# A change to a kernel

A Trainium2 kernel in raw Bass. Each change is traced through the code before it is run; then its result is given, and at the end why.

## The inputs

From the reference program:

~~~python
D_MODEL = 1024
BATCH = 1
SEQ = 1024
DEPTH = 1
N_MEM = 256
HEAD_DIM = 64
N_DIL_HEADS = 8
N_FOX_HEADS = 8
DIL_WIDTH = N_DIL_HEADS * HEAD_DIM
FOX_WIDTH = N_FOX_HEADS * HEAD_DIM
MIX_WIDTH = DIL_WIDTH + FOX_WIDTH
IN_WIDTH = 3 * DIL_WIDTH + 3 * FOX_WIDTH + N_FOX_HEADS
DIL_CONFIGS = ((128, 1), (512, 4), (2048, 16))
BLOCK = 128
N_XATTN_HEADS = 4
XATTN_HEAD_DIM = D_MODEL // N_XATTN_HEADS
D_FF = 4 * D_MODEL
EPS = 1e-6
NEG = -1e30
kernel_name = "hybrid_dilated_fox_block"
_drawn_inputs = setup_inputs
def setup_inputs(seed: int = 0) -> dict:
    key = jax.random.key(seed)
    ks = jax.random.split(key, 16)
    f32 = jnp.float32
    def w(k, shape):
        return jax.random.normal(k, shape, f32) * shape[0] ** -0.5
    def gain(k):
        return 1.0 + 0.05 * jax.random.normal(k, (D_MODEL,), f32)
    return {
        "x": jax.random.normal(ks[0], (BATCH, SEQ, D_MODEL), f32),
        "mem": jax.random.normal(ks[1], (BATCH, N_MEM, D_MODEL), f32),
        "g_mix": gain(ks[2]),
        "w_in": w(ks[3], (D_MODEL, IN_WIDTH)),
        "b_forget": 0.1 * jax.random.normal(ks[4], (N_FOX_HEADS,), f32),
        "w_out": w(ks[5], (MIX_WIDTH, D_MODEL)),
        "g_xattn": gain(ks[6]),
        "g_mem": gain(ks[7]),
        "w_xq": w(ks[8], (D_MODEL, N_XATTN_HEADS * XATTN_HEAD_DIM)),
        "w_xk": w(ks[9], (D_MODEL, N_XATTN_HEADS * XATTN_HEAD_DIM)),
        "w_xv": w(ks[10], (D_MODEL, N_XATTN_HEADS * XATTN_HEAD_DIM)),
        "w_xo": w(ks[11], (N_XATTN_HEADS * XATTN_HEAD_DIM, D_MODEL)),
        "g_mlp": gain(ks[12]),
        "w_up": w(ks[13], (D_MODEL, D_FF)),
        "w_down": w(ks[14], (D_FF, D_MODEL)),
        "g_final": gain(ks[15]),
    }
def setup_inputs(seed=0):
    import zlib
    import numpy as np
    out = dict(_drawn_inputs(seed))
    spreads = {}
    factors = {'b_forget': 2.707, 'g_xattn': 8.0, 'g_mem': 7.854, 'g_mlp': 6.335}
    for name, (base, spread) in spreads.items():
        noise = np.random.default_rng([zlib.crc32(name.encode()), seed]).standard_normal(out[name].shape)
        drawn = base * np.exp(spread * noise) if base else spread * noise
        out[name] = __import__('jax').numpy.asarray(drawn.astype(out[name].dtype))
    for name, factor in factors.items():
        out[name] = (out[name] * factor).astype(out[name].dtype)
    return out
~~~

## The kernel

This version passes the check below. Parts that the changes do not touch are left out, as marked.

~~~python
import math
from contextlib import ExitStack
import numpy as np
import concourse.bass as bass
from concourse import mybir
P = 128
T = 1024
D = 1024
KT = D // P
TT = T // P
HALF = 512
N_MEM = 256
MT = N_MEM // P
HEAD = 64
PAIRS = 8
STEPS = 16
X_HEADS = 4
D_FF = 4096
GROUPS = D_FF // HALF
# ... lines 20 to 30 left out
S_BLOCKS = 11
def gaps():
    room = []
    for u in range(STEPS):
        n, n1 = KEY_BLOCKS[u], KEY_BLOCKS[(u + 1) % STEPS]
        first = 1.0 + 0.15 * n
# ... lines 37 to 89 left out
def hybrid_layer(nc, x, mem, g_mix, w_in, b_forget, w_out, g_xattn, g_mem, w_xq, w_xk, w_xv, w_xo,
                 g_mlp, w_up, w_down, g_final, ident_c, masks_c, bias_c, out):
    f32, f32r = mybir.dt.float32, mybir.dt.float32r
    ALU, ACT, AX = mybir.AluOpType, mybir.ActivationFunctionType, mybir.AxisListType
    x_t = x[0].rearrange("(t p) d -> t p d", p=P)
    out_t = out[0].rearrange("(t p) d -> t p d", p=P)
    mem_t = mem[0].rearrange("(t p) d -> t p d", p=P)
    def k_rows(w):
# ... lines 98 to 103 stand in the diff
        return nc.alloc_sbuf_tensor_at(name, shape, dt, offset=base + int(kb * KB))
    act_hi = at("act_hi", [P, KT, T], f32r, 0)
    act_lo = at("act_lo", [P, KT, T], f32r, 32)
    X = at("X", [P, TT, D], f32, 64)
    ident = at("ident", [P, P], f32, 96)
    row_max = at("row_max", [P, 2], f32, 96.5)
    row_sum = at("row_sum", [P, 2], f32, 96.5625)
    sum_sq = at("sum_sq", [P, 2], f32, 96.625)
# ... lines 112 to 123 left out
    w_hi = [at(f"w_hi{i}", [P, 1024], f32r, kb) for i, kb in enumerate(slot_kb)]
    w_lo = [at(f"w_lo{i}", [P, 1024], f32r, kb + 4) for i, kb in enumerate(slot_kb)]
    raw = [at(f"raw{i}", [P, 1024], f32, 122 + 4 * i) for i in range(2)]
# ... lines 127 to 133 left out
    S = at("S", [P, S_BLOCKS * P], f32, 202)
# ... lines 135 to 149 left out
    c_gain = at("c_gain", [P, D], f32, 182)
    x_hn = [at(f"x_hn{i}", [P, D], f32, kb) for i, kb in enumerate((186, 202))]
    x_gain = at("x_gain", [P, D], f32, 198)
    m_gain = at("m_gain", [P, D], f32, 186)
    m_in = at("m_in", [P, D], f32, 130)
    mT_hi = at("mT_hi", [P, KT, N_MEM], f32r, 190)
    mT_lo = at("mT_lo", [P, KT, N_MEM], f32r, 198)
    kx = at("kx", [P, KT, N_MEM], f32, 150)
    vx = at("vx", [P, MT, D], f32, 98)
    vxT = at("vxT", [P, 2, N_MEM], f32, 130)
# ... lines 160 to 170 stand in the diff
        psS = [ctx.enter_context(nc.psum_tensor(f"psS{i}", [P, 1024], f32)) for i in range(2)]
        psG = [ctx.enter_context(nc.psum_tensor(f"psG{i}", [P, HALF], f32)) for i in range(2)]
        psO = ctx.enter_context(nc.psum_tensor("psO", [P, 2, HALF], f32))
        psX = [psS[0][:], psS[1][:], psO[:].rearrange("p a n -> p (a n)")]
        consts_loaded = sem("consts_loaded")
        b_loaded = sem("b_loaded")
        bias_stored = sem("bias_stored")
        gain_loaded = [sem(f"gain_loaded{i}") for i in range(5)]
# ... lines 179 to 194 left out
        lo_done = sem("lo_done")
        tile_done = sem("tile_done")
        tile_out = sem("tile_out")
# ... lines 198 to 213 left out
        n_sq = sem("n_sq")
# ... lines 215 to 219 left out
        n_hi = sem("n_hi")
        n_lo = sem("n_lo")
        sx_done = sem("sx_done")
        sx_max = sem("sx_max")
        sx_neg = sem("sx_neg")
        sx_exp = sem("sx_exp")
        sx_inv = sem("sx_inv")
        sx_norm = sem("sx_norm")
# ... lines 228 to 235 stand in the diff
        def S_of(u):
            n = KEY_BLOCKS[u % STEPS]
            first = 0 if u % 2 == 0 else S_BLOCKS - n
            return S[:, first * P:(first + n) * P]
        QK_COUNT = {j: n + 1 for n, j in enumerate(j for j, (chunk, _) in enumerate(PAIR_TILES) if chunk != V_)}
        LAST = len(PAIR_TILES) - 1
        SPLIT_AT = {("T", 2): 1, ("PV", 6): 2, ("PV", 13): 3}
        B_BLOCKS = 3 * PAIRS
# ... lines 244 to 247 left out
        OUT_SLOTS = (3, 4, 5, 6, 0, 1, 2, 7)
        XO_SLOTS = (3, 4, 2, 1, 0, 5, 6, 7)
        X_SLOTS = (3, 4)
        MLP_SLOTS = XO_SLOTS
        LAST_COL = (PAIRS - 1) * P
        Y_PARTS = 2 * TT + 2
        OUT_STEPS = (1, 4, 7, 10)
        def raw_of(m):
            if m < 8:
                i = (0, 0, 0, 0, 1, 0, 1, 0)[m]
                return i, (1, 2, 3, 4, 1, 5, 2, 6)[m]
            return m % 2, m // 2 + (3 if m % 2 == 0 else -1)
        N_M, N_C, N_X, N_F = TT, TT + MT, 2 * TT + MT, 3 * TT + MT
        C_OUT, C_XK, C_XV, C_XQ, C_XO, C_MLP = 0, 8, 16, 24, 32, 40
        G_OUT = B_TILES
        G_XK = G_OUT + 2 * TT
        G_XV = G_XK + KT
        G_XQ = G_XV + 2 * KT
# ... lines 266 to 272 stand in the diff
                n = 4 - part
                return psG[part][:, 0:n * P].rearrange("p (k t) -> p k t", t=P), slice(4 * part, 4 * part + n), slice(t * P, (t + 1) * P)
            i = e - 2 * TT
            return psS[i][:, 0:HALF], PAIRS - 1, slice(i * HALF, (i + 1) * HALF)
        block = ctx.enter_context(nc.Block())
        def pair_cols(w, p, j):
            c = (p // 4) * 3 * HALF + {V_: 2, Q_: 0, K_: 1}[j] * HALF + (p % 4) * P
            return w[:, :, c:c + P]
        @block.sync
        def _(sp):
            def gain(i, dst, g):
                sp.dma_start(dst[:], g.rearrange("(a d) -> a d", a=1).to_broadcast([P, D])).then_inc(gain_loaded[i], 16)
            def raw_pair(p, j, col=None):
                src = w_in_k[:, :, bass.ds(col, P)] if col is not None else pair_cols(w_in_k, p, j)
                if not isinstance(p, int) or 3 * p + j:
                    sp.wait_ge(lo_done, p * 3 + j)
                    sp.sem_inc(raw_gate, 1)
                sp.dma_start(raw[0][:].rearrange("p (k n) -> p k n", n=P), src).then_inc(rawB, 16)
            def bias(heads, par):
                for h, head in enumerate(heads):
                    for side, dst in ((0, qb_), (1, klb)):
                        rows4 = bias_rows[bass.ds(head, 1), 4 * side:4 * side + 4, :].rearrange("o r n -> (o r) n")
                        sp.dma_start(dst[par][h][HEAD:HEAD + 4, :].bitcast(f32), rows4).then_inc(bias_loaded[par], 16)
            def raw_block(m, i, src, shape):
                sp.wait_ge(lo_done, m + (B_BLOCKS - 1))
                sp.dma_start(shape(raw[i]), src).then_inc(rawC[i], 16)
            for t in range(TT):
# ... lines 300 to 302 left out
                sp.dma_start(X[:, t, :], x_t[t]).then_inc(x_loaded[t], 16)
# ... lines 304 to 321 left out
            def pair_loads(it, p, par):
# ... lines 323 to 331 left out
                if not static:
                    raw_pair(p + 2, V_, v_col)
                    raw_pair(p + 2, Q_, ((p + 2) // 4) * 1024 + (p + 2) * P)
                    if par == 1:
                        sp.wait_ge(max_done, p * 16 + 16)
                        sp.dma_start(mask[:], masks_c[bass.ds(turn, 1), :, :].rearrange("o p n -> (o p) n")).then_inc(mask_loaded, 16)
# ... lines 338 to 343 left out
            def rows(r):
                return r[:].rearrange("p (k n) -> p k n", n=HALF)
            def cols(r):
                return r[:].rearrange("p (k n) -> p k n", n=P)
            def out_block(m):
                if m == 4:
                    sp.wait_ge(pv_done, PAIRS * STEPS)
                else:
                    before = max([n for n in range(m) if raw_of(n)[0] == raw_of(m)[0]], default=-1)
                    sp.wait_ge(lo_done, B_BLOCKS + before + 1)
                sp.dma_start(rows(raw[raw_of(m)[0]]), two_rows(w_out_k, m // 4, m % 4)).then_inc(rawC[raw_of(m)[0]], 16)
            out_block(0)
            for t in range(TT):
                sp.wait_ge(yt_done, 2 * t + 2)
                sp.dma_start(X[:, t, 0:LAST_COL], x_t[t][:, 0:LAST_COL]).then_inc(x_loaded[t], 16)
# ... lines 359 to 362 left out
            for i in range(2):
                sp.wait_ge(yt_done, 2 * TT + i + 1)
                for t in range(4 * i, 4 * i + 4):
                    sp.dma_start(X[:, t, LAST_COL:D], x_t[t][:, LAST_COL:D]).then_inc(x_rest[i], 16)
# ... lines 367 to 372 left out
            sp.dma_start(m_in[:], mem_t[1]).then_inc(m_loaded[1], 16)
            for first, w in ((C_XK, w_xk_k), (C_XV, w_xv_k), (C_XQ, w_xq_k)):
                with sp.Fori(0, 4) as c:
                    for i in range(2):
                        raw_block(c * 2 + (first + i), i, w[:, :, bass.ds(c * 256 + i * P, P)], cols)
            for m in range(8):
                raw_block(C_XO + m, m % 2, two_rows(w_xo_k, m // 4, m % 4), rows)
                if m == 5:
# ... lines 381 to 398 stand in the diff
                n = len(parts)
                for k, (sh, sl, mh, ml) in enumerate(parts):
                    nc.tensor.matmul(dst, sh, mh, start=(k == 0), stop=False)
                    nc.tensor.matmul(dst, sh, ml, start=False, stop=False)
                    mm = nc.tensor.matmul(dst, sl, mh, start=False, stop=(k == n - 1))
                return mm
            def col_block(slot_hi, slot_lo, k):
                return slot_hi[:, k * P:(k + 1) * P], slot_lo[:, k * P:(k + 1) * P]
            def proj(j, chunk, half, r0, r1, slots):
                for r in range(r0, r1):
                    k, part = divmod(r, 3)
                    hi, lo = col_block(*slots[chunk], k)
# ... lines 411 to 413 left out
                    mm = nc.tensor.matmul(psG[j % 2][:], a, b, start=(r == 0), stop=(r == 23))
                    if r == 23:
                        mm.then_inc(tile_done, 1)
            def scores(par, h, qb, u):
                n = (qb + 1) * P
                rows_q = slice(qb * P, (qb + 1) * P)
                for c in range(0, n, HALF):
                    dst = psS[u % 2][:, c:min(n, c + HALF)]
                    keys = slice(c, min(n, c + HALF))
                    nc.tensor.matmul(dst, qhl[par][h][:, rows_q], khh[par][h][:, keys], start=True, stop=False)
                    mm = nc.tensor.matmul(dst, qb_[par][h][:, rows_q], klb[par][h][:, keys], start=False, stop=True)
                mm.then_inc(qk_done, 1)
            def v_transposes(i, region):
                for b in range(4):
                    c = (4 * i + b) * P
                    mm = nc.tensor.transpose(psS[region][:, HALF + b * P:HALF + (b + 1) * P], vT[:, c:c + P], ident[:])
                mm.then_inc(vt_done, 1)
            def norm_tr(n, src):
# ... lines 432 to 434 left out
                for k in range(KT):
                    mm = nc.tensor.transpose(psS[n % 2][:, k * P:(k + 1) * P], src[:, k * P:(k + 1) * P], ident[:])
                mm.then_inc(n_tr, 1)
# ... lines 438 to 461 left out
            def out_product(t, r):
                k, part = divmod(r, 3)
                tok, cs = slice(t * P, (t + 1) * P), slice((k % 2) * HALF, (k % 2 + 1) * HALF)
                hi, lo = w_hi[OUT_SLOTS[k // 2]][:, cs], w_lo[OUT_SLOTS[k // 2]][:, cs]
# ... lines 466 to 474 left out
            def pair_pe(p, par, has_next):
                for ev in pair_steps(has_next):
                    kind, u = ev[0], ev[1]
                    h, qb = STEP[u % STEPS]
                    if kind == "T":
                        pe.wait_ge(exp_done, p * 16 + (u + 1))
                        for b in range(qb + 1):
                            mm = nc.tensor.transpose(psS[u % 2][:, b * P:(b + 1) * P], S_of(u)[:, b * P:(b + 1) * P], ident[:])
# ... lines 483 to 572 left out
            for t in range(TT):
# ... lines 574 to 579 left out
                for r in range(Y_PRODUCTS if t < 2 else 0, PRODUCTS):
                    mm = out_product(t, r)
# ... lines 582 to 600 left out
            def xv_step(c, i, last):
# ... lines 602 to 607 left out
                for b in range(MT):
                    mm = nc.tensor.transpose(psO[:, i, b * P:(b + 1) * P], vxT[:, i, b * P:(b + 1) * P], ident[:])
# ... lines 610 to 619 left out
            def q_tile(i, half, bank):
                tok = slice(half * HALF, (half + 1) * HALF)
                split_products(psG[bank][:], [(*col_block(w_hi[X_SLOTS[i]], w_lo[X_SLOTS[i]], k), act_hi[:, k, tok], act_lo[:, k, tok])
                                              for k in range(KT)]).then_inc(tile_done, 1)
            with pe.Fori(0, 3) as c:
                for i in range(2):
                    pe.wait_ge(lo_done, c * 2 + (B_BLOCKS + C_XQ + i + 1))
                    for half in range(2):
                        pe.wait_ge(tile_out, c * 4 + (G_XQ + 2 * i + half - 1))
                        q_tile(i, half, half)
            for n, (i, half) in enumerate(Q_LAST[:3]):
                pe.wait_ge(lo_done, B_BLOCKS + C_XQ + 7 + i)
                pe.wait_ge(tile_out, G_XQ + 11 + n)
                q_tile(i, half, n % 2)
            def x_scores(t):
                if t == 0:
                    pe.wait_ge(tile_out, G_XQ + 14)
                if t == TT // 2:
                    pe.wait_ge(tile_out, G_PV)
                if t >= 3:
                    pe.wait_ge(sx_pT, t - 2)
                for h in range(X_HEADS):
                    for c in range(2):
                        mm = nc.tensor.matmul(psX[t % 3][:, h * N_MEM:(h + 1) * N_MEM], qx[:, 2 * h + c, t * P:(t + 1) * P],
                                              kx[:, 2 * h + c, :], start=(c == 0), stop=(c == 1))
                mm.then_inc(sx_done, 1)
            def x_transposes(t):
                pe.wait_ge(sx_norm, t + 1)
                for b in range(2 * X_HEADS):
                    h, c = divmod(b, 2)
                    mm = nc.tensor.transpose(psX[t % 3][:, b * P:(b + 1) * P], Sx[t % 3][:, h, c * P:(c + 1) * P], ident[:])
                mm.then_inc(sx_tr, 1)
            def x_outputs(q, part):
                pe.wait_ge(sx_pT, 2 * q + 2)
                for h in (2 * part, 2 * part + 1):
                    g = G_PV + X_HEADS * q + h
                    pe.wait_ge(tile_out, g - 1)
                    for jj in range(2):
                        j = 2 * h + jj
                        for c in range(MT):
                            mm = nc.tensor.matmul(psG[g % 2][:, jj * 256:(jj + 1) * 256], vx[:, c, j * P:(j + 1) * P],
                                                  pTx[q % 2][:, 2 * h + c, :], start=(c == 0), stop=(c == MT - 1))
                    mm.then_inc(tile_done, 1)
            for ev in X_STEPS:
                if ev[0] == "S":
                    x_scores(ev[1])
                elif ev[0] == "T":
                    x_transposes(ev[1])
                elif ev[0] == "O":
                    x_outputs(*ev[1:])
                elif ev[0] == "Q":
# ... lines 671 to 715 stand in the diff
                nc.scalar.activation(std[:, i], var[:, i], ACT.Sqrt).then_inc(n_std, 1)
            def norm_hi(n, dst):
                act.wait_ge(n_tr, n + 1)
                nc.scalar.activation(dst, psS[n % 2][:].rearrange("p (k t) -> p k t", t=P), ACT.Copy).then_inc(n_hi, 1)
            def act_tile(t):
                return act_hi[:, :, t * P:(t + 1) * P]
            for t in range(TT + 2):
                if t < TT:
                    sq(t, X[:, t, :], (x_loaded[t], 16))
                    root(t)
# ... lines 726 to 733 left out
            def qk_hi_out(j, chunk, half, a):
                tok = slice(half * HALF, (half + 1) * HALF)
                for h in range(2):
                    src = psG[j % 2][h * HEAD:(h + 1) * HEAD, :]
# ... lines 738 to 742 left out
            for j, (chunk, half) in enumerate(FIRST_TILES):
                if chunk in (Q_, K_) and j < PRO_TILES - 1:
                    act.wait_ge(tile_done, j + 1)
                    qk_hi_out(j, chunk, half, 0)
                if chunk == V_ and half == 1:
                    act.wait_ge(tile_out, 5)
# ... lines 749 to 755 left out
            def exp_step(u, value):
                act.wait_ge(max_done, value)
                nc.scalar.activation(S_of(u), S_of(u), ACT.Exp, bias=row_max[:, u % 2:u % 2 + 1], scale=-1.0,
                                     accum_out=row_sum[:, u % 2:u % 2 + 1]).then_inc(exp_done, 1)
            exp_step(0, 1)
            act.wait_ge(cum_stored, 64)
            def block_hi(m, slot, value=None, i=None):
                if m is not None:
                    i, n = raw_of(m)
                    value = 16 * n
                act.wait_ge(rawC[i], value)
                nc.scalar.activation(w_hi[slot][:], raw[i][:], ACT.Copy).then_inc(hi_done, 1)
            def y_hi_out(e):
                act.wait_ge(yt_done, e + 1)
                src, k, tok = y_part(e)
# ... lines 771 to 836 left out
            with act.Fori(0, 4) as c:
                for i in range(2):
                    act.wait_ge(tile_done, c * 4 + (G_XV + 2 * i + 1))
                    block_hi(None, X_SLOTS[i], c * 16 + 16 * raw_of(C_XV + 2 + i)[1], i)
            with act.Fori(0, 3) as c:
                for i in range(2):
                    act.wait_ge(tile_done, c * 4 + (G_XQ + 2 * i + 2))
                    block_hi(None, X_SLOTS[i], c * 16 + 16 * raw_of(C_XQ + 2 + i)[1], i)
            act.wait_ge(tile_done, G_XQ + 15)
# ... lines 846 to 852 left out
            def x_pT(t):
                q = t // 2
                if t % 2 == 0 and q >= 2:
                    act.wait_ge(tile_done, G_PV + X_HEADS * (q - 1))
                act.wait_ge(sx_tr, t + 1)
                o = (t % 2) * P
                nc.scalar.activation(pTx[q % 2][:, :, o:o + P], psX[t % 3].rearrange("p (b t) -> p b t", t=P), ACT.Copy).then_inc(sx_pT, 1)
            def x_out(q, part):
                for h in (2 * part, 2 * part + 1):
                    g = G_PV + X_HEADS * q + h
                    act.wait_ge(tile_done, g + 1)
                    nc.scalar.activation(act_hi[:, 2 * h:2 * h + 2, q * 256:(q + 1) * 256],
                                         psG[g % 2][:].rearrange("p (j t) -> p j t", j=2), ACT.Copy).then_inc(hi_out, 1)
            for ev in X_STEPS:
# ... lines 867 to 872 left out
                elif ev[0] == "Q":
                    act.wait_ge(tile_done, G_XQ + 16)
                    block_hi(C_XO + 1, XO_SLOTS[1])
                    block_hi(C_XO + 2, XO_SLOTS[2])
                if ev == ("O", 2, 1):
                    block_hi(C_XO + 3, XO_SLOTS[3])
            for m in range(4, 8):
                if m == 4:
                    act.wait_ge(tile_done, G_XO)
                block_hi(C_XO + m, XO_SLOTS[m])
            def extra_x(t):
# ... lines 884 to 916 stand in the diff
                nc.vector.tensor_tensor(dst, src, hi.bitcast(f32), ALU.subtract).then_inc(sem_, 1)
            def norm_var(n):
                i = slice(n % 2, n % 2 + 1)
                dve.wait_ge(n_sq, n + 1)
                nc.vector.tensor_scalar(var[:, i], sum_sq[:, i], 1.0 / D, EPS, ALU.mult, ALU.add).then_inc(n_var, 1)
            def norm_scale(n, src, dst, gain_t, *waits):
                i = slice(n % 2, n % 2 + 1)
# ... lines 924 to 926 left out
                nc.vector.scalar_tensor_tensor(newt[:, 0, i], rstd0[:, i], rstd0[:, i], var[:, i], ALU.mult, ALU.mult).then_inc(n_chain, 1)
                dve.wait_ge(n_chain, 4 * n + 2)
                nc.vector.tensor_scalar(newt[:, 1, i], newt[:, 0, i], -0.5, 1.5, ALU.mult, ALU.add).then_inc(n_chain, 1)
                dve.wait_ge(n_chain, 4 * n + 3)
                nc.vector.tensor_tensor(rstd[:, i], rstd0[:, i], newt[:, 1, i], ALU.mult).then_inc(n_chain, 1)
                dve.wait_ge(n_chain, 4 * n + 4)
                for s_, v in waits:
                    dve.wait_ge(s_, v)
                nc.vector.scalar_tensor_tensor(dst[:], src, rstd[:, i], gain_t[:], ALU.mult, ALU.mult).then_inc(n_hn, 1)
# ... lines 936 to 940 left out
            def block_lo(n, slot, src, places=None):
                dve.wait_ge(hi_done, n + 1)
                hi, lo = places or (w_hi[slot], w_lo[slot])
                lo_part(lo[:], src[:], hi[:], lo_done)
            def later_lo(m, slot):
                block_lo(B_BLOCKS + m, slot, raw[raw_of(m)[0]])
            def tile_rest(j, chunk, half, a, hi_count):
                tok = slice(half * HALF, (half + 1) * HALF)
                if chunk == V_:
                    nc.vector.tensor_copy(vT[:, tok], psG[j % 2][:]).then_inc(tile_out, 1)
                else:
                    dve.wait_ge(qk_hi, hi_count)
                    for h in range(2):
                        src = psG[j % 2][h * HEAD:(h + 1) * HEAD, :]
# ... lines 955 to 960 left out
                    e.then_inc(tile_out, 1)
# ... lines 962 to 1139 left out
            def q_out(n, chunk, half, bank):
                dve.wait_ge(tile_done, n + (G_XQ + 1))
                nc.vector.tensor_scalar(qx[:, bass.ds(chunk, 1), half * HALF:(half + 1) * HALF].rearrange("p o n -> p (o n)"),
                                        psG[bank][:], 1.0 / math.sqrt(D // X_HEADS), None, ALU.mult).then_inc(tile_out, 1)
# ... lines 1144 to 1151 left out
            def x_row_max(t):
                dve.wait_ge(sx_done, t + 1)
                nc.vector.tensor_reduce(x_max[:, t % 3, :], psX[t % 3].rearrange("p (h n) -> p h n", n=N_MEM),
                                        AX.X, ALU.max).then_inc(sx_max, 1)
                dve.wait_ge(sx_max, t + 1)
                nc.vector.tensor_scalar(x_neg[:, t % 3, :], x_max[:, t % 3, :], -1.0, None, ALU.mult).then_inc(sx_neg, 1)
            def x_normalise(t):
# ... lines 1159 to 1161 left out
                nc.vector.tensor_tensor(Sx[t % 3][:], Sx[t % 3][:],
                                        x_inv[:, t % 3, :].rearrange("p (h o) -> p h o", o=1).to_broadcast([P, X_HEADS, N_MEM]),
                                        ALU.mult).then_inc(sx_norm, 1)
            def x_out_lo(q, part):
                for h in (2 * part, 2 * part + 1):
                    g = G_PV + X_HEADS * q + h
                    dve.wait_ge(hi_out, X_HEADS * q + h + 1)
                    tok = slice(q * 256, (q + 1) * 256)
                    lo_part(act_lo[:, 2 * h:2 * h + 2, tok], psG[g % 2][:].rearrange("p (j t) -> p j t", j=2),
                            act_hi[:, 2 * h:2 * h + 2, tok], tile_out)
            for ev in X_STEPS:
# ... lines 1173 to 1178 left out
                elif ev[0] == "Q":
                    q_out(15, 7, 1, 1)
                    later_lo(C_XO + 1, XO_SLOTS[1])
                    later_lo(C_XO + 2, XO_SLOTS[2])
                if ev == ("O", 2, 1):
                    later_lo(C_XO + 3, XO_SLOTS[3])
            for m in range(4, 8):
                later_lo(C_XO + m, XO_SLOTS[m])
            for t in range(TT):
                add_residual(G_XO + t, t, 0)
            def extra_x(t):
# ... lines 1190 to 1233 stand in the diff
def _shape_constants():
    ident = np.eye(P, dtype=np.float32)
    delta = (T - P) + np.arange(P)[:, None] - np.arange(T)[None, :]
    times = sum(((delta >= 0) & (delta <= w) & (delta % d == 0)).astype(np.int64) for w, d in DILATIONS)
    dilated = np.where(times > 0, np.log(np.maximum(times, 1)), NEG).astype(np.float32)
    causal = np.where(delta >= 0, 0.0, NEG).astype(np.float32)
    slopes = 2.0 ** -np.arange(1, 9, dtype=np.float64)
    bias = np.zeros((2 * PAIRS, 8, T), np.float32)
    bias[:, (0, 1, 6, 7), :] = 1.0
    alibi = (slopes[:, None] * np.arange(T)[None, :]).astype(np.float32)
    bias[:PAIRS, 2], bias[:PAIRS, 4] = -alibi, alibi
    return {"ident": ident, "masks": np.stack([dilated, dilated, causal, causal]), "bias": bias}
def kernel(**inputs):
# ... lines 1247 to 1250 left out
    for name in _INS:
        a = np.ascontiguousarray(inputs[name])
        arrays[f"in_{name}_dram"] = a
        args.append(nc.dram_tensor(f"in_{name}_dram", a.shape, mybir.dt.from_np(a.dtype), kind="ExternalInput").ap())
    for name, a in _shape_constants().items():
        arrays[f"const_{name}_dram"] = a
        args.append(nc.dram_tensor(f"const_{name}_dram", a.shape, mybir.dt.from_np(a.dtype), kind="ExternalInput").ap())
    args.append(nc.dram_tensor("out_0_dram", (1, T, D), mybir.dt.float32, kind="ExternalOutput").ap())
# ... lines 1259 to 1261 left out
~~~

## The check

Each version is built for the chip and then run in the instruction-level simulator with its race detector on. The run must end, and the outputs must be finite and agree with the reference within bounds. A version can fail by a data race, a semaphore race, a deadlock, NaN or inf, wrong values, a read of memory that it has not written, or a refusal by the build. The simulator fills memory that was never written with NaN and refuses most reads of bytes that still belong to an earlier tile.

## Change 1, to the kernel above

~~~diff
--- before.py
+++ after.py
@@ -98,6 +98,7 @@
         return w.rearrange("(k p) n -> p k n", p=P)
     w_in_k, w_out_k, w_xq_k, w_xk_k, w_xv_k, w_xo_k, w_up_k = map(
         k_rows, (w_in, w_out, w_xq, w_xk, w_xv, w_xo, w_up))
+    a_rows = nc.dram_tensor("a_rows", (D_FF, T), f32).ap()
     bias_rows = nc.dram_tensor("bias_rows", (2 * PAIRS, 8, T), f32).ap()
     base = 16 * KB + 448
     def at(name, shape, dt, kb):
@@ -160,11 +161,21 @@
     qx = at("qx", [P, KT, T], f32, 158)
     Sx = [at(f"Sx{i}", [P, X_HEADS, N_MEM], f32, kb) for i, kb in enumerate((106, 110, 130))]
     pTx = [at(f"pTx{i}", [P, 2 * X_HEADS, 2 * P], f32, 190 + 8 * i) for i in range(2)]
-    r_ff = at("r_ff", [P, 2, HALF], f32, 130)
-    a_hi = at("a_hi", [P, 4, T], f32r, 174)
-    a_lo = at("a_lo", [P, 4, T], f32r, 190)
-    f_hn = [at(f"f_hn{i}", [P, D], f32, 106 + 4 * i) for i in range(2)]
-    f_gain = at("f_gain", [P, D], f32, 114)
+    r_ff = at("r_ff", [P, 4, HALF], f32, 174)
+    act_f = [at(f"act_f{i}", [P, KT, T], f32, 32 * i) for i in range(2)]
+    early, late = slice(0, HALF), slice(HALF, T)
+    def quarter_at(name, dt, kb):
+        return at(name, [P, 4, HALF], dt, kb)[:]
+    A11, B11, A12, B21 = (quarter_at(name, f32, kb) for name, kb in (("qA11", 198), ("qB11", 182), ("qA12", 190), ("qB21", 122)))
+    A21, A22 = act_f[0][:, 0:4, early], act_f[0][:, 4:8, early]
+    B12, B22 = act_f[1][:, 0:4, early], act_f[1][:, 4:8, early]
+    SA, SB = act_f[0][:, 4:8, late], act_f[1][:, 4:8, late]
+    opA = [(quarter_at("opA0_hi", f32r, 134), quarter_at("opA0_lo", f32r, 142)), (act_hi[:, 0:4, late], act_lo[:, 0:4, late])]
+    opB = [(quarter_at(f"opB{i}_hi", f32r, kb), quarter_at(f"opB{i}_lo", f32r, kb + 8)) for i, kb in enumerate((106, 150))]
+    f_hn = [at(f"f_hn{i}", [P, D], f32, 98 + 4 * i) for i in range(2)]
+    f_gain = at("f_gain", [P, D], f32, 130)
+    f_sq = at("f_sq", [P, D], f32, 166)
+    shared = quarter_at("shared", f32, 174)
     with ExitStack() as ctx:
         def sem(name):
             return ctx.enter_context(nc.semaphore(name))
@@ -228,8 +239,17 @@
         sx_tr = sem("sx_tr")
         sx_pT = sem("sx_pT")
         hi_out = sem("hi_out")
-        relu_out = sem("relu_out")
+        up_out = sem("up_out")
         sq_out = sem("sq_out")
+        a_stored = [sem(f"a_stored{c}") for c in range(4)]
+        quarter_loaded = {name: sem(f"{name}_loaded") for name in ("A11", "A12", "A21", "A22", "B11", "B12", "B21", "B22")}
+        sums_made = sem("sums_made")
+        op_hi = sem("op_hi")
+        op_done = sem("op_done")
+        part_done = sem("part_done")
+        part_out = sem("part_out")
+        shared_set = sem("shared_set")
+        shared_added = sem("shared_added")
         out_stored = [sem(f"out_stored{i}") for i in range(2)]
         PRO_TILES = len(FIRST_TILES)
         B_TILES = PRO_TILES + 7 * len(PAIR_TILES)
@@ -266,7 +286,17 @@
         G_PV = G_XQ + 2 * KT
         G_XO = G_PV + 2 * KT
         G_MLP = G_XO + 2 * TT
-        MLP_TILES = 8 + 2 * TT
+        DOWN = (((0, 0),), ((0, 0),), ((1, 1), (0, 1)), (), ((0, 1),), (), ((1, 0),))
+        DOWN_GROUPS = D_FF // T
+        N_PARTS = DOWN_GROUPS * len(DOWN)
+        def part_bank(n, s):
+            low = (psS[0][:, 0:HALF], psS[0][:, HALF:T], psS[1][:, 0:HALF], psS[1][:, HALF:T])
+            high = (psG[0][:], psG[1][:], psO[:, 0, :], psO[:, 1, :])
+            return (low, high)[n % 2][s]
+        def x_part(i, j, s):
+            return X[:, 4 * i + s, j * HALF:(j + 1) * HALF]
+        def shared_out(g, i, j, s):
+            return 12 * g + {(0, 1): s + 1, (1, 0): 2 * s + 5, (1, 1): 2 * s + 6}[i, j]
         def y_part(e):
             if e < 2 * TT:
                 t, part = divmod(e, 2)
@@ -381,18 +411,87 @@
                     sp.wait_ge(tile_done, G_XO)
                     gain(3, x_gain, g_mlp)
             with sp.Fori(0, GROUPS) as g:
-                for i in range(8):
-                    if i < 4:
-                        raw_block(g * 8 + (C_MLP + i), i % 2, w_up_k[:, :, bass.ds(g * HALF + i * P, P)], cols)
-                    else:
-                        raw_block(g * 8 + (C_MLP + i), i % 2, w_down[bass.ds(g * HALF + (i - 4) * P, P), :], lambda r: r[:])
-            sp.wait_ge(tile_done, G_MLP + (GROUPS - 1) * MLP_TILES + 8)
+                for i in range(4):
+                    raw_block(g * 4 + (C_MLP + i), i % 2, w_up_k[:, :, bass.ds(g * HALF + i * P, P)], cols)
+            def quarter(src, g, ff, half):
+                rows = src[g * T + ff * HALF:g * T + (ff + 1) * HALF, half * HALF:(half + 1) * HALF]
+                return rows.rearrange("(k p) n -> p k n", p=P)
+            def a_quarter(name, dst, g, ff, half):
+                for c in range(4):
+                    sp.wait_ge(a_stored[c], 16 * (2 * (2 * g + ff) + half + 1))
+                sp.dma_start(dst, quarter(a_rows, g, ff, half)).then_inc(quarter_loaded[name], 16)
+            def w_quarter(name, dst, g, ff, half):
+                sp.dma_start(dst, quarter(w_down, g, ff, half)).then_inc(quarter_loaded[name], 16)
+            sp.wait_ge(tile_done, G_MLP + 16)
+            a_quarter("A11", A11, 0, 0, 0)
+            w_quarter("B11", B11, 0, 0, 0)
+            a_quarter("A12", A12, 0, 1, 0)
+            sp.wait_ge(lo_done, B_BLOCKS + C_MLP + 4 * GROUPS)
+            w_quarter("B21", B21, 0, 1, 0)
             gain(4, f_gain, g_final)
+            sp.wait_ge(tile_done, G_MLP + 8 * (GROUPS - 1) + 4)
+            a_quarter("A21", A21, 0, 0, 1)
+            a_quarter("A22", A22, 0, 1, 1)
+            w_quarter("B12", B12, 0, 0, 1)
+            w_quarter("B22", B22, 0, 1, 1)
+            for g in range(1, DOWN_GROUPS):
+                n, c = 7 * (g - 1), 8 * (g - 1)
+                sp.wait_ge(op_done, n + 1)
+                sp.wait_ge(sums_made, c + 2)
+                w_quarter("B11", B11, g, 0, 0)
+                sp.wait_ge(op_done, n + 2)
+                sp.wait_ge(sums_made, c + 6)
+                a_quarter("A12", A12, g, 1, 0)
+                w_quarter("B21", B21, g, 1, 0)
+                sp.wait_ge(sums_made, c + 7)
+                a_quarter("A11", A11, g, 0, 0)
+                sp.wait_ge(op_done, n + 5)
+                sp.wait_ge(sums_made, c + 8)
+                w_quarter("B22", B22, g, 1, 1)
+                sp.wait_ge(op_done, n + 6)
+                a_quarter("A21", A21, g, 0, 1)
+                w_quarter("B12", B12, g, 0, 1)
+                sp.wait_ge(op_done, n + 7)
+                a_quarter("A22", A22, g, 1, 1)
             for t in range(TT):
                 sp.wait_ge(n_hn, N_F + t + 1)
                 sp.dma_start(out_t[t], f_hn[t % 2][:]).then_inc(out_stored[t % 2], 16)
             for i in range(2):
                 sp.wait_ge(out_stored[i], 16 * TT // 2)
+        @block.gpsimd
+        def _(pool):
+            with pool.Fori(0, GROUPS) as g:
+                for j in range(8):
+                    half, c = divmod(j, 4)
+                    pool.wait_ge(sq_out, g * 8 + (j + 1))
+                    pool.dma_start(a_rows[bass.ds(g * HALF + c * P, P), half * HALF:(half + 1) * HALF],
+                                   r_ff[:, c, :]).then_inc(a_stored[c], 16)
+            def combine(dst, a, b):
+                nc.gpsimd.tensor_tensor(dst, a, b, ALU.subtract).then_inc(sums_made, 1)
+            for g in range(DOWN_GROUPS):
+                n, loaded = 7 * g, 16 * (g + 1)
+                if g:
+                    pool.wait_ge(op_done, n - 2)
+                else:
+                    pool.wait_ge(tile_done, G_MLP + 8 * GROUPS)
+                pool.wait_ge(quarter_loaded["A21"], loaded)
+                pool.wait_ge(quarter_loaded["A22"], loaded)
+                nc.gpsimd.tensor_tensor(SA, A21, A22, ALU.add).then_inc(sums_made, 1)
+                if g:
+                    pool.wait_ge(op_done, n)
+                pool.wait_ge(quarter_loaded["B11"], loaded)
+                pool.wait_ge(quarter_loaded["B12"], loaded)
+                combine(SB, B12, B11)
+                pool.wait_ge(op_done, n + 3)
+                pool.wait_ge(quarter_loaded["A11"], loaded)
+                combine(SA, SA, A11)
+                pool.wait_ge(quarter_loaded["B22"], loaded)
+                combine(SB, B22, SB)
+                pool.wait_ge(op_done, n + 4)
+                combine(SA, A12, SA)
+                combine(SB, SB, B21)
+                combine(A21, A11, A21)
+                combine(B12, B22, B12)
         @block.tensor
         def _(pe):
             def split_products(dst, parts, last_inc=None):
@@ -671,45 +770,56 @@
                     pe.wait_ge(tile_out, G_XQ + 14)
                     q_tile(1, 1, 1)
             residual_product(G_XO, C_XO, XO_SLOTS, N_X, x_hn, (0, 1), lambda half, t: None)
-            def mlp_group(g):
+            def up_group(g, par, first=False):
                 for j in range(8):
                     half, c = divmod(j, 4)
-                    first = isinstance(g, int)
+                    slot = MLP_SLOTS[4 * par + c]
                     if half == 0:
-                        pe.wait_ge(lo_done, g * 8 + (B_BLOCKS + C_MLP + c + 1))
+                        pe.wait_ge(lo_done, g * 4 + (B_BLOCKS + C_MLP + c + 1))
                     if first and c == 0:
                         pe.wait_ge(n_lo, N_X + (half + 1) * TT // 2)
-                    pe.wait_ge(tile_out, g * MLP_TILES + (G_MLP + j - 1))
+                    if first and j < 2:
+                        pe.wait_ge(tile_out, G_MLP + j - 1)
+                    else:
+                        pe.wait_ge(up_out, g * 8 + (j - 1))
                     tok = slice(half * HALF, (half + 1) * HALF)
-                    split_products(psG[j % 2][:], [(*col_block(w_hi[MLP_SLOTS[c]], w_lo[MLP_SLOTS[c]], k), act_hi[:, k, tok], act_lo[:, k, tok])
+                    split_products(psG[j % 2][:], [(*col_block(w_hi[slot], w_lo[slot], k), act_hi[:, k, tok], act_lo[:, k, tok])
                                                    for k in range(KT)]).then_inc(tile_done, 1)
                     if first and j == 1:
                         last_norm_trs(N_X, x_hn)
-                for t in range(TT):
-                    for half in range(2):
-                        j = 8 + 2 * t + half
-                        cs = slice(half * HALF, (half + 1) * HALF)
-                        if t == 0 and half == 0:
-                            pe.wait_ge(lo_done, g * 8 + (B_BLOCKS + C_MLP + 8))
-                        pe.wait_ge(tile_out, g * MLP_TILES + (G_MLP + j - 1))
-                        tok = slice(t * P, (t + 1) * P)
-                        split_products(psG[half][:], [(a_hi[:, c, tok], a_lo[:, c, tok], w_hi[MLP_SLOTS[4 + c]][:, cs], w_lo[MLP_SLOTS[4 + c]][:, cs])
-                                                      for c in range(4)]).then_inc(tile_done, 1)
-            mlp_group(0)
-            with pe.Fori(1, GROUPS) as g:
-                mlp_group(g)
+            up_group(0, 0, True)
+            with pe.Fori(0, GROUPS // 2 - 1) as it:
+                up_group(it * 2 + 1, 1)
+                up_group(it * 2 + 2, 0)
+            up_group(GROUPS - 1, 1)
+            def down_part(n):
+                a_op, b_op = opA[n % 2], opB[n % 2]
+                pe.wait_ge(op_done, n + 1)
+                for s in range(4):
+                    if n >= 2:
+                        pe.wait_ge(part_out, 4 * (n - 2) + s + 1)
+                    elif n == 1 and s < 2:
+                        pe.wait_ge(up_out, 8 * GROUPS)
+                    tok = slice(s * P, (s + 1) * P)
+                    for k in range(4):
+                        for r, (a, b) in enumerate(((0, 0), (0, 1), (1, 0))):
+                            mm = nc.tensor.matmul(part_bank(n, s), a_op[a][:, k, tok], b_op[b][:, k, :],
+                                                  start=(k == 0 and r == 0), stop=(k == 3 and r == 2))
+                    mm.then_inc(part_done, 1)
+            for n in range(N_PARTS):
+                down_part(n)
         @block.scalar
         def _(act):
             def split_hi(dst, src, sem_, *waits):
                 for s_, v in waits:
                     act.wait_ge(s_, v)
                 nc.scalar.activation(dst, src, ACT.Copy).then_inc(sem_, 1)
-            def sq(n, src, *waits):
+            def sq(n, src, *waits, squares=psO[:].rearrange("p a n -> p (a n)")):
                 for s_, v in waits:
                     act.wait_ge(s_, v)
                 if n:
                     act.wait_ge(n_sq, n)
-                nc.scalar.activation(psO[:].rearrange("p a n -> p (a n)"), src, ACT.Square, accum_out=sum_sq[:, n % 2:n % 2 + 1]).then_inc(n_sq, 1)
+                nc.scalar.activation(squares, src, ACT.Square, accum_out=sum_sq[:, n % 2:n % 2 + 1]).then_inc(n_sq, 1)
             def root(n):
                 i = slice(n % 2, n % 2 + 1)
                 act.wait_ge(n_var, n + 1)
@@ -884,33 +994,62 @@
                 if t in (1, 2, 3, 4):
                     block_hi(C_MLP + t - 1, MLP_SLOTS[t - 1])
             residual_norm_act(G_XO, N_X, extra_x)
-            def mlp_group(g, first, last):
+            def op_hi_out(n):
+                g, pos = divmod(n, 7)
+                loaded, sums = 16 * (g + 1), 8 * g
+                a, b = ((A11, B11), (A12, B21), (SA, SB), (SA, SB), (SA, B22), (A21, B12), (A22, SB))[pos]
+                a_made = ((quarter_loaded["A11"], loaded), (quarter_loaded["A12"], loaded), (sums_made, sums + 1), (sums_made, sums + 3),
+                          (sums_made, sums + 5), (sums_made, sums + 7), (quarter_loaded["A22"], loaded))[pos]
+                b_made = ((quarter_loaded["B11"], loaded), (quarter_loaded["B21"], loaded), (sums_made, sums + 2), (sums_made, sums + 4),
+                          (quarter_loaded["B22"], loaded), (sums_made, sums + 8), (sums_made, sums + 6))[pos]
+                if n >= 2:
+                    act.wait_ge(part_done, 4 * (n - 1))
+                else:
+                    act.wait_ge(tile_done, G_MLP + 8 * (GROUPS - 1 + n))
+                act.wait_ge(*a_made)
+                nc.scalar.activation(opA[n % 2][0], a, ACT.Copy).then_inc(op_hi, 1)
+                act.wait_ge(*b_made)
+                nc.scalar.activation(opB[n % 2][0], b, ACT.Copy).then_inc(op_hi, 1)
+            def up_group(g, par, first=False, last=False):
                 for j in range(8):
                     half, c = divmod(j, 4)
-                    act.wait_ge(tile_done, g * MLP_TILES + (G_MLP + j + 1))
-                    act.wait_ge(tile_out, g * MLP_TILES + (G_MLP + j - 1))
-                    nc.scalar.activation(r_ff[:, j % 2, :], psG[j % 2][:], ACT.Relu).then_inc(relu_out, 1)
-                    act.wait_ge(sq_out, g * 8 + (j + 1))
-                    nc.scalar.activation(a_hi[:, c, half * HALF:(half + 1) * HALF], r_ff[:, j % 2, :], ACT.Copy).then_inc(hi_out, 1)
+                    act.wait_ge(tile_done, g * 8 + (G_MLP + j + 1))
+                    if not first or half:
+                        act.wait_ge(a_stored[c], g * 32 + 16 * half)
+                    nc.scalar.activation(r_ff[:, c, :], psG[j % 2][:], ACT.Relu).then_inc(up_out, 1)
                     if first and j == 1:
                         last_norm_his(N_X)
                     if first and 2 <= j < 6:
                         block_hi(C_MLP + 2 + j, MLP_SLOTS[2 + j])
-                    if half == 0 and not first:
-                        block_hi(None, MLP_SLOTS[4 + c], g * 64 + 16 * raw_of(C_MLP + 4 + c)[1], c % 2)
-                    if half == 1 and not last and not first:
-                        block_hi(None, MLP_SLOTS[c], g * 64 + 16 * raw_of(C_MLP + 8 + c)[1], c % 2)
-                if first:
-                    for c in range(4):
-                        block_hi(C_MLP + 8 + c, MLP_SLOTS[c])
-            mlp_group(0, True, False)
-            with act.Fori(1, GROUPS - 1) as g:
-                mlp_group(g, False, False)
-            mlp_group(GROUPS - 1, False, True)
+                    if not first and not last and j % 2 == 0:
+                        m = j // 2
+                        block_hi(None, MLP_SLOTS[4 * (1 - par) + m], g * 32 + 16 * raw_of(C_MLP + 4 + m)[1], m % 2)
+                    if last and j == 4:
+                        op_hi_out(0)
+            up_group(0, 0, True)
+            with act.Fori(0, GROUPS // 2 - 1) as it:
+                up_group(it * 2 + 1, 1)
+                up_group(it * 2 + 2, 0)
+            up_group(GROUPS - 1, 1, last=True)
+            for n in range(N_PARTS):
+                if n + 1 < N_PARTS:
+                    op_hi_out(n + 1)
+                if n % 7 == 0:
+                    g = n // 7
+                    for s in range(4):
+                        act.wait_ge(part_done, 4 * n + s + 1)
+                        if g:
+                            act.wait_ge(shared_added, shared_out(g - 1, 1, 1, s))
+                        else:
+                            act.wait_ge(a_stored[s], 16 * 2 * GROUPS)
+                        nc.scalar.activation(shared[:, s, :], part_bank(n, s), ACT.Copy).then_inc(shared_set, 1)
             for t in range(TT):
-                n = N_F + t
-                sq(n, X[:, t, :], (tile_out, G_MLP + (GROUPS - 1) * MLP_TILES + 8 + 2 * t + 2))
-                root(n)
+                i, s = divmod(t, 4)
+                waits = [(shared_added, shared_out(DOWN_GROUPS - 1, i, 1, s))]
+                if i:
+                    waits.append((part_out, 4 * (N_PARTS - 1) + s + 1))
+                sq(N_F + t, X[:, t, :], *waits, squares=f_sq[:])
+                root(N_F + t)
         @block.vector
         def _(dve):
             def lo_part(dst, src, hi, sem_):
@@ -1190,44 +1329,89 @@
                 if t in (1, 2, 3, 4):
                     later_lo(C_MLP + t - 1, MLP_SLOTS[t - 1])
             residual_norm_dve(G_XO, N_X, x_hn, x_gain, gain_loaded[3], extra_x)
-            def mlp_group(g, first, last):
+            def op_lo_out(n, side):
+                hi, lo = (opA, opB)[side][n % 2]
+                pos = n % 7
+                src = ((A11, A12, SA, SA, SA, A21, A22), (B11, B21, SB, SB, B22, B12, SB))[side][pos]
+                dve.wait_ge(op_hi, 2 * n + side + 1)
+                e = nc.vector.tensor_tensor(lo, src, hi.bitcast(f32), ALU.subtract)
+                if side:
+                    e.then_inc(op_done, 1)
+            def share(i, j, s):
+                nc.vector.tensor_tensor(x_part(i, j, s), x_part(i, j, s), shared[:, s, :], ALU.add).then_inc(shared_added, 1)
+            def part_add(n, s):
+                pos = n % 7
+                dve.wait_ge(part_done, 4 * n + s + 1)
+                g = n // 7
+                if pos == 0:
+                    dve.wait_ge(shared_set, 4 * g + s + 1)
+                if pos == 3:
+                    dve.wait_ge(part_out, 4 * (n - 3) + s + 1)
+                if pos == 5:
+                    dve.wait_ge(shared_added, shared_out(g, 0, 1, s))
+                if pos in (3, 5):
+                    e = nc.vector.tensor_tensor(shared[:, s, :], shared[:, s, :], part_bank(n, s), ALU.add)
+                for i, j in DOWN[pos]:
+                    if pos == 2 and g:
+                        dve.wait_ge(shared_added, shared_out(g - 1, i, j, s))
+                    if pos == 6:
+                        dve.wait_ge(shared_added, shared_out(g, i, j, s))
+                    before = max([m for m in range(n) if (i, j) in DOWN[m % 7]], default=None)
+                    if before is not None:
+                        dve.wait_ge(part_out, 4 * before + s + 1)
+                    src = shared[:, s, :] if pos == 0 else part_bank(n, s)
+                    e = nc.vector.tensor_tensor(x_part(i, j, s), x_part(i, j, s), src, ALU.subtract if pos == 6 else ALU.add)
+                e.then_inc(part_out, 1)
+                if pos in (4, 5):
+                    dve.wait_ge(part_out, 4 * n + s + 1)
+                    for i, j in (((0, 1),), ((1, 0), (1, 1)))[pos - 4]:
+                        share(i, j, s)
+            def up_group(g, par, first=False, last=False):
                 for j in range(8):
                     half, c = divmod(j, 4)
-                    cs = slice(half * HALF, (half + 1) * HALF)
-                    dve.wait_ge(relu_out, g * 8 + (j + 1))
-                    nc.vector.tensor_tensor(r_ff[:, j % 2, :], r_ff[:, j % 2, :], r_ff[:, j % 2, :], ALU.mult).then_inc(sq_out, 1)
-                    dve.wait_ge(hi_out, g * 8 + (2 * KT + j + 1))
-                    lo_part(a_lo[:, c, cs], r_ff[:, j % 2, :], a_hi[:, c, cs], tile_out)
+                    dve.wait_ge(up_out, g * 8 + (j + 1))
+                    nc.vector.tensor_tensor(r_ff[:, c, :], r_ff[:, c, :], r_ff[:, c, :], ALU.mult).then_inc(sq_out, 1)
                     if first and j == 1:
                         last_norm_los(N_X)
                     if first and 2 <= j < 6:
                         later_lo(C_MLP + 2 + j, MLP_SLOTS[2 + j])
-                    if half == 0 and not first:
-                        block_lo(g * 8 + (B_BLOCKS + C_MLP + 4 + c), MLP_SLOTS[4 + c], raw[c % 2])
-                    if half == 1 and not last and not first:
-                        block_lo(g * 8 + (B_BLOCKS + C_MLP + 8 + c), MLP_SLOTS[c], raw[c % 2])
-                for t in range(TT):
-                    for half in range(2):
-                        dve.wait_ge(tile_done, g * MLP_TILES + (G_MLP + 8 + 2 * t + half + 1))
-                        cs = slice(half * HALF, (half + 1) * HALF)
-                        nc.vector.tensor_tensor(X[:, t, cs], X[:, t, cs], psG[half][:], ALU.add).then_inc(tile_out, 1)
-                    if first and 1 <= t <= 4:
-                        later_lo(C_MLP + 7 + t, MLP_SLOTS[t - 1])
-                    if last:
-                        final_norm(t)
-            def final_norm(t):
+                    if not first and not last and j % 2 == 0:
+                        m = j // 2
+                        block_lo(g * 4 + (B_BLOCKS + C_MLP + 4 + m), MLP_SLOTS[4 * (1 - par) + m], raw[m % 2])
+                    if last and j == 4:
+                        op_lo_out(0, 0)
+                        op_lo_out(0, 1)
+            def final_var(t):
                 norm_var(N_F + t)
-                if t:
-                    final_scale(t - 1)
             def final_scale(t):
                 n = N_F + t
                 if t >= 2:
                     dve.wait_ge(out_stored[n % 2], 16 * (t // 2))
                 norm_scale(n, X[:, t, :], f_hn[n % 2], f_gain, (gain_loaded[4], 16))
-            mlp_group(0, True, False)
-            with dve.Fori(1, GROUPS - 1) as g:
-                mlp_group(g, False, False)
-            mlp_group(GROUPS - 1, False, True)
+            up_group(0, 0, True)
+            with dve.Fori(0, GROUPS // 2 - 1) as it:
+                up_group(it * 2 + 1, 1)
+                up_group(it * 2 + 2, 0)
+            up_group(GROUPS - 1, 1, last=True)
+            for n in range(N_PARTS):
+                if n + 1 < N_PARTS:
+                    op_lo_out(n + 1, 0)
+                part_add(n, 0)
+                if n + 1 < N_PARTS:
+                    op_lo_out(n + 1, 1)
+                for s in range(1, 4):
+                    if n == N_PARTS - 2:
+                        final_var(s - 1)
+                    part_add(n, s)
+                    if n == N_PARTS - 2:
+                        final_scale(s - 1)
+                    if n == N_PARTS - 1:
+                        final_var(3 + s)
+                        final_scale(3 + s)
+                if n == N_PARTS - 2:
+                    final_var(3)
+                    final_scale(3)
+            final_var(TT - 1)
             final_scale(TT - 1)
 _INS = ["x", "mem", "g_mix", "w_in", "b_forget", "w_out", "g_xattn", "g_mem", "w_xq", "w_xk", "w_xv", "w_xo",
         "g_mlp", "w_up", "w_down", "g_final"]
~~~

### Trace

**1. Hunks in order.**
- DRAM `a_rows` [4096,1024] is added.
- SBUF map: `r_ff` becomes 8 KB at 174. `A11` is at 198, `B11` at 182, `A12` at 190, `B21` at 122. `A21`, `A22`, `SA` alias `act_hi`; `B12`, `B22`, `SB` alias `act_lo`. `opA`/`opB` sit at 134, 142, 106, 150 and in `act_hi/lo[:, 0:4, late]`. `f_hn` 98, `f_gain` 130, `f_sq` 166, `shared` 174.
- Semaphores: `relu_out` goes; `up_out`, `a_stored`, `quarter_loaded`, `sums_made`, `op_hi`, `op_done`, `part_done`, `part_out`, `shared_set`, `shared_added` come.
- `DOWN`, `part_bank` and `shared_out` are defined.
- SP loads four blocks per group, then quarters. A GpSimd block stores activations and forms sums.
- PE, ACT and DVE: the up groups shrink to 8 tiles, followed by 28 seven-product parts.

**2. Is the algebra right?** In order, GpSimd forms S1=A21+A22, T1=B12-B11, S2=S1-A11, T2=B22-T1, S4=A12-S2, T4=T2-B21, S3=A11-A21, T3=B22-B12. The parts are P1=A11B11, P2=A12B21, P5=S1T1, P6=S2T2, P3=S4B22, P7=S3T3, P4=A22T4. `DOWN` gives C11+=P1+P2 and puts P5 in both (1,1) and (0,1). `shared` becomes P1+P6; position 4 adds P3 and `shared` to (0,1). Position 5 adds P7 to `shared` and shares it to (1,0) and (1,1). Position 6 subtracts P4 from (1,0). That is the Winograd form of the product, and its signs agree. Stored rows are ff and columns tokens, so `quarter(a_rows, g, ff, half)` yields the lhsT layout that PE slices.

**3. Weight blocks.** SP runs m=40..71, with `raw_block` waiting `lo_done` for block m-2. Group 0 consumes 44..47 at j=2..5. Group g≥1 consumes 40+4(g+1)+m at even j, with value `g * 32 + 16 * raw_of(C_MLP + 4 + m)[1]`: two loads per raw buffer per group. Group 6 loads group 7's blocks, and the last group loads none. The destination set `4 * (1 - par)` was last read by group g-1; ACT already holds `tile_done` ≥ G_MLP+8g+1, so that group has finished. Counts agree at groups 1, 3 and 7.

**4. Up tiles and stores.** PE waits `up_out` ≥ 8g+j-1, which is the Relu of tile j-2 in the same `psG` bank. For group 0, j<2 uses `tile_out` up to G_MLP, which the residual adds still reach. `r_ff[:, c]` is rewritten after `act.wait_ge(a_stored[c], g * 32 + 16 * half)`: group 0 half 1 needs 16, group 3 half 0 needs 96, group 7 half 1 needs 240. Each `a_stored[c]` therefore has one store in flight, so the Trainium skill's warning (DMA page) about two DMAs filling one count does not arise. The GpSimd store follows `sq_out`.

**5. First loads: can a quarter land on live bytes?** `A11` covers `x_gain` and `x_hn[1]`, and `B11` covers `x_hn[0]`. SP waits `tile_done` G_MLP+16, after PE's `last_norm_trs` in group 0. `B21` covers both raw buffers and waits for all 72 blocks in `lo_done`. `A21`, `A22`, `B12`, `B22` overwrite early tokens after `G_MLP + 8 * (GROUPS - 1) + 4`, when tiles 0–3 of group 7 are complete; the remaining tiles read late tokens only. `SA`/`SB` are late and wait for G_MLP+64. Each a-quarter waits its store count, e.g. A12 of g=0 needs 48: group 1, half 0.

**6. Operand buffers.** `slot_kb` is left out. The old `f_hn` at 106 and `f_gain` at 114, loaded after the last up phase, fit slots from the par-0 half; the order 98, 106, 114, 134, 142, 150, 158, 166 fits all printed aliases, but is an inference. Operand 0 (134–150, 106–122) is then group 6's weights, and ACT waits for 8·7 tiles. Operand 1 waits for all 64. For n≥2 the wait `part_done` 4(n-1) covers part n-2, the previous reader. The low half follows `op_hi` on DVE, and PE waits `op_done` n+1.

**7. Can a sum be overwritten early?** SA becomes S2 after `op_done` n+3, when operand 2 is finished, and S4 after n+4. Both waits also follow earlier sums transitively, since ACT needed `sums_made`; this supplies the completion wait the Trainium skill asks for between dependent Pool instructions. For g≥1, S1 waits n-2 (position 4 done with SA) and T1 waits n (position 6 done with SB). Reloads match their last readers: B11 after op 1 and sum 2; A12/B21 after op 2 and sum 6; A11 after sum 7; B22 after op 5 and sum 8; A21/B12 after op 6; A22 after op 7. GpSimd operands are all SBUF.

**8. Deadlock?** At j=4 of group 7, ACT blocks in `op_hi_out(0)` on A11 and B11, which need only earlier groups, so PE's later tiles are not in the cycle. In steady state DVE runs op n+1 low A, part n block 0, then low B; ACT emits both highs of n+1 before `shared`. Operand 3 needs sum 4, which needs `op_done` 3, finished in DVE's trip n=1. Operand 7 needs A11's second load, reached after sum 7, itself behind `op_done` 4. No cycle appears.

**9. PSUM banks.** Parts alternate between the four `psS` banks and `psG`+`psO`. Part 0 has no PSUM wait: the last `psS` readers are the norm high and low copies, ordered by PE's group 0 wait on `n_lo` N_X+8. Part 1 waits `up_out` 64 for `psG`; `psO` squares ended before those norms. Part n≥2 waits `part_out` of n-2, block s. At position 0 that count follows `shared_set`, hence ACT's read. Final squares now go to `f_sq`, leaving `psO` alone. Each DVE add has at most one PSUM input.

**10. `shared` and X.** `shared_added` goes 1–4 at position 4, then 5–12 as pairs at position 5; `shared_out` agrees. ACT's refill for g=1, s=2 waits 10, the last reader of that block. First fill waits `a_stored[s]` 256, so every store has left those bytes. Position 3 waits position 0's `part_out`; position 5 waits the (0,1) share. X adds wait their previous part, or the share where that wrote last.

**11. Tail.** Rows 0–3 need (0,1) of g=3, available before trip n=26; ACT reaches the squares after `op_hi_out(27)`, so `final_var(0)` can be met. Rows 4–7 wait `part_out` 109..112 and shares. DVE does blocks 0 and 1 before `final_var(4)`, and block 3 before `final_var(6)`. `f_hn` reuse keeps `out_stored`.

**12. Weighing.** Nothing followed reached a failure. The riskiest new access is the DMA into `act_hi`/`act_lo` while group 7 still multiplies, closed by `sp.wait_ge(tile_done, G_MLP + 8 * (GROUPS - 1) + 4)` and the early/late split. Residual doubt lies in the unseen slot addresses and in rounding through the extra sums. The forecast is a pass.

Verdict before the run: it passes the check (chance of passing: 83 in 100).

### Result

The version passed the check. It also gave the right result on a Trainium2 chip.

## Why change 1 passed

A near version failed with a data race:

~~~text
RaceCondition: Single-core race (core 0)
READ(X_51) without proper synchronization with prior op WRITE(X_51) which is DVE instruction #1105, but this READ is only synchronized with DVE instructions through #1104.
Prior Instruction I-10236 : DVE TensorTensor wait:S[part_done]>=2 out=[dt.float32@X_51_set+1024:[[8192, 128], [1, 512]]] in=[dt.float32@X_51_set+1024:[[8192, 128], [1, 512]], dt.float32@psS0_set+512:[[1024, 128], [1, 512]]] op=AluOpType.add  update:S[part_out]++1
[cut]
~~~

From that version to this one (the hunks that bear on the fault; 5 others are left out):

~~~diff
--- before.py
+++ after.py
@@ -1331,11 +1338,33 @@
                 if side:
                     e.then_inc(op_done, 1)
+            def share(i, j, s):
+                nc.vector.tensor_tensor(x_part(i, j, s), x_part(i, j, s), shared[:, s, :], ALU.add).then_inc(shared_added, 1)
             def part_add(n, s):
                 pos = n % 7
                 dve.wait_ge(part_done, 4 * n + s + 1)
-                for i, j, op in DOWN[pos][2]:
-                    t, cs = 4 * i + s, slice(j * HALF, (j + 1) * HALF)
-                    e = nc.vector.tensor_tensor(X[:, t, cs], X[:, t, cs], part_bank(pos, s), op)
+                g = n // 7
+                if pos == 0:
+                    dve.wait_ge(shared_set, 4 * g + s + 1)
+                if pos == 3:
+                    dve.wait_ge(part_out, 4 * (n - 3) + s + 1)
+                if pos == 5:
+                    dve.wait_ge(shared_added, shared_out(g, 0, 1, s))
+                if pos in (3, 5):
+                    e = nc.vector.tensor_tensor(shared[:, s, :], shared[:, s, :], part_bank(n, s), ALU.add)
+                for i, j in DOWN[pos]:
+                    if pos == 2 and g:
+                        dve.wait_ge(shared_added, shared_out(g - 1, i, j, s))
+                    if pos == 6:
+                        dve.wait_ge(shared_added, shared_out(g, i, j, s))
+                    before = max([m for m in range(n) if (i, j) in DOWN[m % 7]], default=None)
+                    if before is not None:
+                        dve.wait_ge(part_out, 4 * before + s + 1)
+                    src = shared[:, s, :] if pos == 0 else part_bank(n, s)
+                    e = nc.vector.tensor_tensor(x_part(i, j, s), x_part(i, j, s), src, ALU.subtract if pos == 6 else ALU.add)
                 e.then_inc(part_out, 1)
+                if pos in (4, 5):
+                    dve.wait_ge(part_out, 4 * n + s + 1)
+                    for i, j in (((0, 1),), ((1, 0), (1, 1)))[pos - 4]:
+                        share(i, j, s)
             def up_group(g, par, first=False, last=False):
                 for j in range(8):
~~~

The place most likely to break was the run of VectorE adds into the same half-row of `X`. Part 0, block 1 writes `x_part(0, 0, 1)`, and part 1, block 1 reads it back.

`part_add` keeps this right with `dve.wait_ge(part_out, 4 * before + s + 1)`. With `before` = 0 and s = 1 it waits for 2, which is the increment of that very write. An add into `X` whose last writer was a share waits for that share's `shared_added`, and each share itself waits for `part_out`.

The near version's `part_add` waited only for `part_done`. Its message names the write: `X` at +1024, `part_done>=2`, `psS0` at +512, hence part 0, block 1. The reader is cut off; likely it is part 1's add to the same block.

DVE `#1104` is likely `op_lo_out(1, 1)`, issued just before. Its `op_done` reaches PE and returns through `part_done`, which orders block 0 but not block 1.

The rule comes from the message and from the Trainium skill's VectorE page: a same-engine read-after-write on VectorE needs a wait or an explicit drain. That page also measured that one intervening operation removed the stale read, so harm from the near version on a chip is unclear (not run).

The trace in hindsight. The forecast was right. Step 10 decided it with "X adds wait their previous part, or the share where that wrote last", the order missing from the near version, though it worked no numbers for that wait. Step 1's "28 seven-product parts" is false: `N_PARTS` is 28 parts in all, four groups of seven, and one part is a single product of quarters. Step 7 states the Trainium skill's Pool rule too widely: the skill's warning concerns reads of partitions that a different Q7 core wrote, and each of these sums spans all 128 partitions, so each core reads back only its own sums; the waits on `op_done` order them here in any case. The other counts recompute: 48, 240, 256, 10 and 109..112 agree. Step 6 rested on the left-out `slot_kb`; the passing run settles that doubt and the rounding doubt for the check. The chip's right result is separate evidence that the change works there.

To carry over. When one VectorE add is split into several accumulating into the same SBUF bytes, check for each block that the later add waits for an increment that covers the earlier add, its own or a later one; a cross-engine chain may cover only the first block.
